# A change to a kernel

A Trainium2 kernel in Tile. Each change is traced through the code before it is run; then its result is given, and at the end why.

## The inputs

From the reference program:

~~~python
D_MODEL = 1024
BATCH = 1
SEQ = 256
DEPTH = 1
N_META = 16
HEAD_DIM = 64
ATTN_HEADS = (D_MODEL // 2) // HEAD_DIM
KV_HEADS = 2
GQA_GROUP = ATTN_HEADS // KV_HEADS
ATTN_WIDTH = ATTN_HEADS * HEAD_DIM
KV_WIDTH = KV_HEADS * HEAD_DIM
LRU_WIDTH = D_MODEL // 2
LRU_BLOCKS = 8
LRU_BLOCK = LRU_WIDTH // LRU_BLOCKS
LRU_C = 8.0
CONV_WIDTH = 4
WINDOW = 128
BLOCK = 128
PAD = BLOCK - N_META
MIX_WIDTH = ATTN_WIDTH + LRU_WIDTH
IN_WIDTH = ATTN_WIDTH + 2 * KV_WIDTH + 2 * LRU_WIDTH
D_FF = 4 * D_MODEL
EPS = 1e-6
NEG = -1e30
HEAD_DIM_2 = 128
N_HEADS_MOBA = 8
N_HEADS_GDN = 8
MOBA_WIDTH = N_HEADS_MOBA * HEAD_DIM_2
GDN_WIDTH = N_HEADS_GDN * HEAD_DIM_2
MOBA_BLOCK = 256
MOBA_TOPK = 3
MOBA_Q_CHUNK = 32
GDN_CHUNK = 64
ROPE_THETA = 10000.0
D_FF_2 = -(-8 * D_MODEL // (3 * 256)) * 256
PLE_DIM = 256
IN_SIZES = (MOBA_WIDTH, MOBA_WIDTH, MOBA_WIDTH, 3 * GDN_WIDTH, GDN_WIDTH,
            N_HEADS_GDN, N_HEADS_GDN, D_MODEL, D_MODEL)
IN_WIDTH_2 = int(sum(IN_SIZES))
def setup_inputs(seed=0):
    out = dict(first_inputs(seed))
    for name, value in second_inputs(seed + 1).items():
        if name != "x":
            out[name + "_2"] = value
    return out
def setup_inputs(seed=0):
    import zlib
    import numpy as np
    out = dict(_drawn_inputs(seed))
    spreads = {}
    factors = {'b_a': 30.738, 'b_x': 8.0, 'attn_sinks': 8.0}
    for name, (base, spread) in spreads.items():
        noise = np.random.default_rng([zlib.crc32(name.encode()), seed]).standard_normal(out[name].shape)
        drawn = base * np.exp(spread * noise) if base else spread * noise
        out[name] = __import__('jax').numpy.asarray(drawn.astype(out[name].dtype))
    for name, factor in factors.items():
        out[name] = (out[name] * factor).astype(out[name].dtype)
    return out
~~~

## The kernel

This version passes the check below. Parts that the changes do not touch are left out, as marked.

~~~python
from contextlib import ExitStack
import numpy as np
import concourse.bass as bass
from concourse import mybir
from concourse._compat import with_exitstack
F32 = mybir.dt.float32
F32R = mybir.dt.float32r
BF16 = mybir.dt.bfloat16
AF = mybir.ActivationFunctionType
ALU = mybir.AluOpType
AX = mybir.AxisListType
PSUM = bass.MemoryType.PSUM
P = 128
D = 1024
KD = D // P
T = 256
NM = 16
GW = 544
TM = T + NM
EPS = 1e-6
NEG = -1e30
NW, NR, NG, TAIL = 9, 3, 38, 5
HOP, AHEAD, SLACK, LEAD, URGENT = 0.2, 1.2, 0.0, 1.4, 2
ADD, SUB, MUL, MAX = ALU.add, ALU.subtract, ALU.mult, ALU.max
CST = {}
_off = 0
for _n, _w in (("mask_a", 144), ("mask_b", 256), ("mask_c", 256), ("mle", 128), ("mgt", 128),
               ("lvl", 3 * 128), ("nsl", 128), ("bd", 128), ("eye", 16), ("tri", 128), ("cos", 256), ("sin", 256)):
    CST[_n] = (_off, _w)
    _off += _w
NCST = _off
VEC = {}
_off = 0
for _n, _w in (("conv_w", 16), ("conv_b", 4), ("b_a", 4), ("b_x", 4), ("lam", 4), ("conv2", 96), ("gdn", 1)):
    VEC[_n] = (_off, _w)
    _off += _w
NVEC = _off
ROWS = {"g_pre_mix": 0, "g_post_mix": 1, "g_pre_ffn": 2, "g_post_ffn": 3, "ln_pre_mix": 4,
        "ln_post_mix": 5, "ln_pre_ffn": 6, "ln_post_ffn": 7, "ln_ple": 8}
WARM = 5
ORDER = "0 1 ga 2 3 pa z gb"
SAME = dict(act=0.1, dve=0.12, pool=0.1, pe=0.0, dma=0.0)
class Clock:
    def __init__(self):
        self.now = dict.fromkeys(("act", "dve", "pool", "pe", "dma"), 0.0)
        self.done, self.read, self.by = {}, {}, {}
        self.bank, self.user = {}, {}
    def of(self, *tiles):
        return max((self.done.get(t.tensor.name, 0.0) for t in tiles), default=0.0)
    def step(self, eng, cost, outs, ins):
        t = self.now[eng]
        for n in ins:
            t = max(t, self.done.get(n, 0.0) + (HOP if self.by.get(n) != eng else SAME[eng]))
            if n in self.bank:
                t = max(t, self.bank[n] if self.user.get(n) != eng else 0.0)
        for n in outs:
            if n in self.bank:
                t = max(t, self.read.get(n, 0.0), self.done.get(n, 0.0) if self.by.get(n) != eng else 0.0)
        end = t + cost
        self.now[eng] = end - 2.0 if eng == "dma" else end
        for n in ins:
            self.read[n] = max(self.read.get(n, 0.0), end)
            if n in self.bank:
                self.bank[n], self.user[n] = end, eng
        for n in outs:
            self.done[n], self.by[n] = end, eng
class Soon(tuple):
    pass
class Timed:
    def __init__(self, clock, eng, name):
        self.clock, self.eng, self.name = clock, eng, name
    def __getattr__(self, op):
        call = getattr(self.eng, op)
        def f(*args, **kw):
            r = call(*args, **kw)
            aps = [(k, x) for k, x in list(enumerate(args)) + list(kw.items()) if hasattr(x, "tensor")]
            outs = [x.tensor.name for k, x in aps if k in (0, "out", "accum_out")]
            ins = [x.tensor.name for k, x in aps if k not in (0, "out", "accum_out")]
            o = args[0] if args else kw["out"]
            n = o.free_size()
            if "dma" in op:
                self.clock.step("dma", 2.0 + 3.1e-6 * n * o.partition_size() * 4, outs, ins)
                return r
            if self.name == "pe":
                if op == "transpose":
                    cost = 0.11
                elif kw["rhs"].dtype == F32R:
                    cost = max(0.104, 0.422e-3 * n)
                else:
                    cost = max(0.207, 1.69e-3 * n)
            elif self.name == "act":
                cost = 0.06 + 0.833e-3 * n + (0.093 if "accum_out" in kw else 0.0)
            elif self.name == "dve":
                m = max(x.free_size() for k, x in aps)
                cost = 0.07 + 1.04e-3 * m + (0.06 if op == "scalar_tensor_tensor" else 0.0)
            else:
                cost = 0.46 if kw.get("op") == ALU.pow else 0.09 + 2.1e-3 * n
            self.clock.step(self.name, cost, outs, ins)
            return r
        return f
@with_exitstack
def griffin_then_moba_gdn_kernel(ctx: ExitStack, tc, a, out):
    nc = tc.nc
    clk = Clock()
    act, dve, pool, pe, dma = (Timed(clk, e, n) for e, n in (
        (nc.scalar, "act"), (nc.vector, "dve"), (nc.gpsimd, "pool"), (nc.tensor, "pe"), (nc.sync, "dma")))
    cp = ctx.enter_context(tc.tile_pool(name="cp", bufs=1))
    wp = ctx.enter_context(tc.tile_pool(name="wp", bufs=NW))
    hp = ctx.enter_context(tc.tile_pool(name="hp", bufs=1))
    pp = ctx.enter_context(tc.tile_pool(name="pp", bufs=8, space=PSUM))
    dp = ctx.enter_context(tc.tile_pool(name="dp", bufs=1, space=bass.MemoryType.DRAM))
    ctx.enter_context(tc.manual_schedule())
    def pt():
        t = pp.tile([P, 512], F32, tag="ps", name="ps")
        clk.bank[t.tensor.name] = 0.0
        return t
    def gt(n=512, dt=F32, nm="g"):
        return hp.tile([P, GW], dt, tag="g", name=nm, bufs=NG)[:, :n]
    def gr(nm="gr"):
        return [gt(dt=F32R, nm=nm) for _ in range(2)]
    def small(nm, shape, bufs=1):
        return hp.tile(list(shape), F32, tag=nm, name=nm, bufs=bufs)
    def a3(ap, n):
        return ap.rearrange("p (a b) -> p a b", a=n)
    def bc4(ap, n=4):
        return ap.unsqueeze(1).to_broadcast([P, n, ap.shape[1]])
    def bcr(ap, n, w=P):
        return ap.unsqueeze(2).to_broadcast([P, n, w])
    def blk(j):
        return slice(j * P, (j + 1) * P)
    def sub(tiles, k):
        if k // 2 >= len(tiles) or tiles[k // 2] is None:
            return None
        return [x[:, (k % 2) * T:(k % 2 + 1) * T] for x in tiles[k // 2]]
    def mm(o, l, r, start=True, stop=True):
        pe.matmul(o, lhsT=l, rhs=r, start=start, stop=stop)
    def mm3(o, l, r, start, stop):
        mm(o, l[0], r[0], start, False)
        mm(o, l[0], r[1], False, False)
        mm(o, l[1], r[0], False, stop)
    def hilo(src, hi, lo, eng=None):
        act.activation(hi, src, AF.Copy)
        (eng or dve).tensor_tensor(lo, src, hi.bitcast(F32), op=SUB)
    def tr4(src):
        ps = pt()
        for j in range(4):
            pe.transpose(ps[:, blk(j)], src[:, blk(j)], ident)
        return ps
    ident = cp.tile([P, P], F32, name="ident")
    cst = cp.tile([P, NCST], F32, name="cst")
    vec = cp.tile([P, NVEC], F32, name="vec")
    bcv = cp.tile([P, 24], F32, name="bcv")
    mhalf = cp.tile([P, 8], F32, name="mhalf")
    ones = cp.tile([P, 1], F32, name="ones")
    def C(n, i=0, w=None):
        o, full = CST[n]
        return cst[:, o + i:o + i + (full if w is None else w)]
    def V(n, i, w=1):
        o, _ = VEC[n]
        return vec[:, o + i:o + i + w]
    jobs, posts, sides = [], [], []
    END = object()
    pos = dict(dma=0, prep=0, base=0, use=0, free=0)
    flat, raws, wts, half, extras, lows = [], {}, {}, [], {}, []
    def job(srcs, fn):
        jobs.append((srcs, fn))
    def weight_dma():
        i = pos["dma"]
        if i < len(flat):
            raws[i] = wp.tile([P, D], F32, tag="raw", name="raw", bufs=NR)
            clk.now["dma"] = max([clk.now["dma"]] + lows[i - NR:i - NR + 1] * (i >= NR))
            dma.dma_start(raws[i], flat[i])
            pos["dma"] += 1
            if i in extras:
                extras[i]()
    def low_eng(i):
        return pool if i < 2 else dve
    def prep():
        i = pos["prep"]
        if not half:
            assert i < pos["free"] + NW
            while pos["dma"] <= i:
                weight_dma()
            half[:] = [wp.tile([P, D], F32R, tag=n, name=n) for n in ("whi", "wlo")]
            hilo(*[x[:, 0:512] for x in [raws[i]] + half], low_eng(i))
            return
        hilo(*[x[:, 512:D] for x in [raws.pop(i)] + half], low_eng(i))
        lows.append(clk.of(half[1]))
        wts[i] = tuple(half)
        half.clear()
        pos["prep"] += 1
        while pos["dma"] < min(len(flat), pos["prep"] + NR):
            weight_dma()
    def arrival():
        return clk.of(raws[pos["prep"]]) if pos["prep"] in raws else 1e9
    def prefetch():
        while pos["prep"] < min(len(flat), pos["free"] + NW) and (
                pos["prep"] < pos["use"] + URGENT or
                max(clk.now["act"], clk.now["dve"], arrival()) < clk.now["pe"] + AHEAD):
            prep()
    def weight(j):
        i = pos["base"] + j
        pos["use"] = max(pos["use"], i + 1)
        while pos["prep"] <= i:
            prep()
        return wts[i]
    def free(j):
        pos["free"] = pos["base"] + j
        for i in [i for i in wts if i < pos["free"]]:
            del wts[i]
    def advance(s):
        y = next(s[1], END)
        if y is END:
            sides.remove(s)
        else:
            s[0] = () if y is None else y if isinstance(y, (tuple, list)) else (y,)
        return y is not END and y is not None
    def side(g, first=False):
        s = [(), g]
        sides.insert(0 if first else len(sides), s)
        advance(s)
    def tick(weights=True):
        for fn in posts[:]:
            posts.remove(fn)
            fn()
        for s in sides[:]:
            while s in sides and clk.of(*s[0]) + HOP <= clk.now["pe"] + (LEAD if isinstance(s[0], Soon) else SLACK):
                if not advance(s):
                    break
        if weights:
            prefetch()
    def idle():
        for fn in posts[:]:
            posts.remove(fn)
            fn()
        ts = [clk.of(*s[0]) + HOP for s in sides]
        if ts:
            i = ts.index(min(ts))
            clk.now["pe"] = max(clk.now["pe"], ts[i])
            advance(sides[i])
        prefetch()
    def run():
        for srcs, _ in jobs:
            flat.extend(srcs)
        for srcs, fn in jobs:
            if pos["base"]:
                tick()
            fn()
            free(len(srcs))
            pos["base"] += len(srcs)
        while posts or sides:
            idle()
    def kview(w, n):
        return [[x[:, i * (D // n):(i + 1) * (D // n)] for i in range(n)] for x in w]
    def gain(n, scale=None, eng=dma):
        t = [gt(nm="gain") for _ in range(2)]
        for j in range(2):
            eng.dma_start(t[j], a["rows"][ROWS[n], j * 512:(j + 1) * 512].partition_broadcast(P))
            if scale is not None:
                pool.tensor_scalar(t[j], t[j], scale, None, op0=MUL)
        return t
    def pow_mhalf(dst, ss, scale, eps, eng):
        r, c = ss.shape
        ms = small("ms", (P, 8), 8)
        eng.tensor_scalar(ms[:r, :c], ss, scale, eps, op0=MUL, op1=ADD)
        pool.tensor_tensor(dst, ms[:r, :c], mhalf[:r, :c], op=ALU.pow)
    def sq_half(ss, j, src):
        r = src.shape[0]
        junk = hp.tile([P, 512], BF16, tag="junk", name="junk", bufs=2)
        act.activation(junk[:r], src, AF.Square, scale=1.0 / 32, accum_out=ss[:r, j:j + 1])
    def rstd(ss, r, eps):
        ms = small("ms", (P, 8), 8)
        dve.scalar_tensor_tensor(ms[:r, 0:1], in0=ss[:r, 0:1], scalar=eps, in1=ss[:r, 1:2], op0=ADD, op1=ADD)
        pool.tensor_tensor(ms[:r, 1:2], ms[:r, 0:1], mhalf[:r, 0:1], op=ALU.pow)
        return ms[:r, 1:2]
    def norm_of(hv, eps=EPS):
        ss = small("ss", (P, 2), 8)
        for j in range(2):
            sq_half(ss, j, hv[j])
        return rstd(ss, hv[0].shape[0], eps)
    def now(g):
        for _ in g:
            pass
    def u_T(us, dst, col):
        r = us[0].shape[0]
        for j in range(2):
            yield us[j]
            ps = a3(pt(), 4)
            for k in range(4):
                pe.transpose(ps[:, k, :r], us[j][:, blk(k)], ident[:r, :r])
            hilo(ps[:, :, :r], dst[0][:, 4 * j:4 * j + 4, col:col + r], dst[1][:, 4 * j:4 * j + 4, col:col + r])
    def uT_tiles():
        return [hp.tile([P, KD, TM], F32R, tag=f"uT{i}", name=f"uT{i}") for i in range(2)]
    def ucol(u, c0, n):
        return lambda k: [x[:, k, c0:c0 + n] for x in u]
    def ws_pair(src, rhs, post):
        st = {}
        def fn(m):
            if m == 0:
                st["ps"] = pt()
            w = kview(weight(0), KD)
            for k in range(KD):
                mm3(st["ps"][:, m * T:(m + 1) * T], [x[k] for x in w], when(lambda: rhs(k)), k == 0, k == KD - 1)
                if k % 2:
                    tick()
            if m == 1:
                posts.append(lambda: post(st["ps"]))
        for m in range(2):
            job([src[m]], lambda m=m: fn(m))
    def ws_one(src, rhs, n, post):
        def fn():
            ps = pt()
            w = kview(weight(0), KD)
            for k in range(KD):
                mm3(ps[:, :n], [x[k] for x in w], rhs()(k), k == 0, k == KD - 1)
                if k % 2:
                    tick()
            posts.append(lambda: post(ps))
        job([src], fn)
    def tok_mm(ps, t, kk, w, u, cols=slice(0, 512)):
        w = kview(w, 2)
        for k in range(2):
            mm3(ps[t][:, 0:cols.stop - cols.start], [x[:, 2 * kk + k, blk(t)] for x in u], [x[k][:, cols] for x in w],
                kk == 0 and k == 0, kk == 3 and k == 1)
            tick()
    def tok_group(src, u, post):
        st = {}
        def fn(kk):
            if kk == 0:
                st["ps"] = [pt(), pt()]
            for t in range(2):
                tok_mm(st["ps"], t, kk, weight(0), u())
                if kk == 3:
                    posts.append(lambda t=t: post(st["ps"], t))
        for kk in range(4):
            job([src[kk]], lambda kk=kk: fn(kk))
    def tok_split(groups, after=None, cut=()):
# ... lines 338 to 340 left out
            def part(g, t, ks):
                u = U.get("next") or U["u"]
                for kk in ks:
                    c = 0
                    for x, n in zip(ps[g][t], widths[g]):
                        cols = slice(c, c + n)
                        tok_mm({t: x}, t, kk, weight(4 * g + kk), u, cols)
                        if kk == 3:
                            posts.append(lambda x=x, cols=cols: groups[g][1]({t: x}, t, *([cols] if cut else [])))
                        c += n
# ... lines 351 to 366 left out
    def when(u):
        while u() is None:
            idle()
        return u()
    def ko1(acc, w, u, j, t, first, last):
        mm3(acc[t][j], [x[:, blk(t)] for x in u], [x[j] for x in w], first, last)
    def ko(acc, src, u, first):
        def fn():
            if first:
                acc[:] = [[pt(), pt()] for t in range(2)]
            w = kview(weight(0), 2)
            for t in range(2):
                for j in range(2):
                    ko1(acc, w, when(u), j, t, first, False)
                    tick()
        job([src], fn)
    ready = {}
    def ko_tail(acc, srcs, us, chain):
        n = len(srcs)
        def fn():
            ready.update({0: False, 1: False})
            fin = set()
            for t in range(2):
                for j in range(2):
                    for i in range(n):
                        ko1(acc, kview(weight(i), 2), when(us[i]), j, t, False, i == n - 1)
                        if t and j:
                            free(i + 1)
                        tick()
                    fin.add((t, j))
                    if j == 0:
                        side(chain(acc, t, fin), True)
        job(list(srcs), fn)
    def chain_norm(g1, hv, eps, g2, dst, raw_T=False):
        def chain(acc, t, fin):
            ss = small("ss", (P, 2), 8)
            m = []
            for j in range(2):
                while (t, j) not in fin:
                    yield
                yield Soon([acc[t][j]])
                m.append(gt(nm="m"))
                sq_half(ss, j, acc[t][j])
                dve.tensor_tensor(m[j], acc[t][j], g1[j], op=MUL)
            yield Soon([ss])
            rs = rstd(ss, P, eps)
            yield Soon([rs])
            s2 = small("ss", (P, 2), 8)
            for j in range(2):
                dve.scalar_tensor_tensor(hv[t][j], in0=m[j], scalar=rs, in1=hv[t][j], op0=MUL, op1=ADD)
                if not raw_T:
                    sq_half(s2, j, hv[t][j])
            us = hv[t]
            if not raw_T:
                yield Soon([s2])
                rs = rstd(s2, P, EPS)
                us = []
                yield Soon([rs])
                for j in range(2):
                    us.append(gt(nm="u"))
                    dve.scalar_tensor_tensor(us[j], in0=hv[t][j], scalar=rs, in1=g2[j], op0=MUL, op1=MUL)
            yield from u_T(us, dst(), t * P)
            ready[t] = True
        return chain
    def softplus(dst, src, n):
        e = small("sp_e", (P, 16))[:, :n]
        act.activation(e, src, AF.Abs)
        act.activation(e, e, AF.Exp, scale=-1.0)
        s = small("sp_s", (P, 16))[:, :n]
        dve.tensor_scalar(s, e, 2.0, None, op0=ADD)
        dve.reciprocal(s, s)
        pool.tensor_tensor(s, s, e, op=MUL)
        s2 = small("sp_s2", (P, 16))[:, :n]
        pool.tensor_tensor(s2, s, s, op=MUL)
        p = small("sp_p", (P, 16))[:, :n]
        pool.tensor_scalar(p, s2, 2.0 / 19, None, op0=MUL)
        for c in (17, 15, 13, 11, 9, 7, 5, 3, 1):
            pool.tensor_scalar(p, p, 2.0 / c, None, op0=ADD)
            pool.tensor_tensor(p, p, s if c == 1 else s2, op=MUL)
        pool.tensor_scalar(s, src, 0.0, None, op0=MAX)
        pool.tensor_tensor(dst, s, p, op=ADD)
    def softmax4(parts, scale, sink, norm):
        mx = small("s_m", (P, 4), 4)
        sm = small("s_r", (P, 8), 4)
        for i, (s, src, mask, red) in enumerate(parts):
            dve.scalar_tensor_tensor(s, in0=src, scalar=scale, in1=mask, op0=MUL, op1=ADD)
            for x, (c0, c1) in red:
                dve.tensor_reduce(mx[:, c0:c1], x, axis=AX.X, op=MAX)
        if sink is not None:
            dve.tensor_tensor(a3(mx, 2), a3(mx, 2), sink, op=MAX)
        dve.tensor_scalar(mx, mx, -1.0, None, op0=MUL)
        yield mx
        for k, x in enumerate(norm):
            act.activation(x, x, AF.Exp, bias=mx[:, k:k + 1], accum_out=sm[:, k:k + 1])
        if sink is not None:
            dve.tensor_tensor(a3(mx, 2), a3(mx, 2), sink, op=ADD)
            act.activation(sm[:, 4:8], mx, AF.Exp)
        yield sm
        if sink is not None:
            dve.tensor_tensor(sm[:, 0:4], sm[:, 0:4], sm[:, 4:8], op=ADD)
        dve.reciprocal(sm[:, 0:4], sm[:, 0:4])
        for k, x in enumerate(norm):
            eng = pool if k < 2 else dve
            eng.tensor_scalar(x, x, sm[:, k:k + 1], None, op0=MUL)
        yield norm
    hh = [hp.tile([P, D], F32, name=f"h{t}") for t in range(2)]
    h = [[x[:, 0:512], x[:, 512:1024]] for x in hh]
    e_d = dp.tile([P, 2048], F32, name="e_d")
    praw = gt()
    wab = [gt() for i in range(2)]
    U = {}
    G = {}
    xmt = wp.tile([P, D], F32, tag="raw", name="xmt", bufs=NR)
    xm = [xmt[:NM, j * 512:(j + 1) * 512] for j in range(2)]
    dma.dma_start(xmt[:33], a["meta"])
    dma.dma_start(hh[0], a["x"][0:P, :])
    dma.dma_start(ident, a["ident"])
    dma.dma_start(praw, a["pT"])
    warm = small("warm", (P, P))
    dve.memset(warm, 1.0)
    dve.memset(mhalf, -0.5)
    dve.memset(ones, 1.0)
    hb, nl, spl, c4 = (small(n, (P, w)) for n, w in (("hb", 8), ("nl", 4), ("spl", 4), ("c4", 8)))
    def lru_consts():
        dve.tensor_scalar(hb, V("b_a", 0, 8), 0.5, None, op0=MUL)
        dve.tensor_scalar(nl, V("lam", 0, 4), -1.0, None, op0=MUL)
        softplus(spl, nl, 4)
        pool.tensor_scalar(c4[:, 0:4], spl, -4.0, None, op0=MUL)
        pool.tensor_scalar(c4[:, 4:8], spl, 4.0, None, op0=MUL)
    def x_dma():
        dma.dma_start(hh[1], a["x"][P:T, :])
    def vec_dma():
        dma.dma_start(vec, a["vec"])
    def attn_dma():
        dma.dma_start(bcv, a["bc"].partition_broadcast(P))
        dma.dma_start(cst[:, :400], a["cst"][:, :400])
    def cst_dma():
        dma.dma_start(cst[:, 400:], a["cst"][:, 400:])
    extras.update({0: x_dma, 1: vec_dma, 3: lambda: dma.dma_start(wab[0], a["wab"][0]), 4: lambda: dma.dma_start(wab[1], a["wab"][1]),
                   7: attn_dma, 20: cst_dma})
    def start():
        u = U["u"] = uT_tiles()
        for _ in range(NR - 1):
            weight_dma()
        gps = [pt(), pt()]
        for _ in range(WARM):
            mm(gps[0][:, 0:P], warm, warm)
        for j in range(2):
            mm(gps[j], warm[32:33, :], xmt[32:33, j * 512:(j + 1) * 512])
        def square(hv):
            ss = small("ss", (P, 2), 8)
            for j in range(2):
                sq_half(ss, j, hv[j])
            return ss
        def scaled(hv, rs):
            r = hv[0].shape[0]
            us = [gt(nm="u")[:r] for j in range(2)]
            for j in range(2):
                dve.scalar_tensor_tensor(us[j], in0=hv[j], scalar=rs, in1=gps[j][:r], op0=MUL, op1=MUL)
            return us
        accs = [[pt(), pt()] for t in range(2)]
        def ple(c, ts):
            for t in ts:
                for j in range(2):
                    ko1(accs, kview(weight(c), 2), [x[:, c * T:(c + 1) * T] for x in pT], j, t, c == 0, c == 1)
        ssm, ss0 = square(xm), square(h[0])
        rsm, rs0 = rstd(ssm, NM, EPS), rstd(ss0, P, EPS)
        pT = gr()
        hilo(praw, *pT, pool)
        us0 = scaled(h[0], rs0)
        usm = scaled(xm, rsm)
        prep()
        weight(0)
        now(u_T(us0, u, NM))
        ss1 = square(h[1])
        now(u_T(usm, u, 0))
        rs1 = rstd(ss1, P, EPS)
        us1 = scaled(h[1], rs1)
        ple(0, (0,))
        weight(1)
        now(u_T(us1, u, NM + P))
        ple(0, (1,))
        prep()
        prep()
        ple(1, (0, 1))
        def spill():
            lru_consts()
            for t in range(2):
                for j in range(2):
                    yield
                    ev = gt(nm="ev")
                    act.activation(ev, accs[t][j], AF.Copy)
                    k = 2 * t + j
                    dma.dma_start(e_d[:, k * 512:(k + 1) * 512], ev)
        side(spill())
    job([a["wple"][0], a["wple"][1]], start)
    w1 = a["w1in"]
    S1 = dict(q=[], kv=[], mix=[None] * 4, lru=[], conv=[])
    def uc(c0, n):
        return lambda k: [x[:, k, c0:c0 + n] for x in U["u"]]
    def kv_post(c, ps):
        t = gt(TM)
        act.activation(t, ps[:, :TM], AF.Copy)
        S1["kv"].append(t)
        if c == 1:
            side(v_tok(t))
    def v_tok(vT):
        yield vT
        ps = pt()
        pe.transpose(ps[:NM, 0:P], vT[:, 0:NM], ident)
        for t in range(2):
            pe.transpose(ps[:, blk(1 + t)], vT[:, NM + t * P:NM + (t + 1) * P], ident)
        vtok = S1["vtok"] = a3(gt(3 * P), 3)
        dve.tensor_copy(vtok[:NM, 0, :], ps[:NM, 0:P])
        dve.tensor_copy(vtok[:, 1:3, :], a3(ps[:, P:3 * P], 2))
    def attn(j):
        qt, kT = S1["q"][j], S1["kv"][0]
        yield qt, kT
        pss = [pt(), pt()]
        for t in range(2):
            for b in range(2):
                r = slice(64 * b, 64 * b + 64)
                c, c0 = (slice(0, 144), 0) if t == 0 else (slice(144, 400), NM)
                mm(pss[b][:, c], qt[r, blk(t)], kT[r, c0:c0 + c.stop - c.start])
        sink = bcv[:, j:j + 5:4].unsqueeze(2).to_broadcast([P, 2, 2])
        s = [gt(400), gt(400)]
        pr = [s[b][:, c] for b in range(2) for c in (slice(0, 144), slice(144, 400))]
        yield from softmax4([(s[b], pss[b][:, 0:400], C("mask_a", 0, 400),
                              [(pr[2 * b + t], (2 * b + t, 2 * b + t + 1)) for t in range(2)]) for b in range(2)],
                            0.125, sink, pr)
        ps = [pt(), pt()]
        pT_ = [gt(), gt()]
        for b in range(2):
            p0, p1 = pr[2 * b:2 * b + 2]
            pe.transpose(ps[0][:, blk(b)], p0[:, NM:144], ident)
            pe.transpose(ps[0][:NM, blk(2 + b)], p0[:, 0:NM], ident)
            for kt in range(2):
                pe.transpose(ps[1][:, blk(2 * b + kt)], p1[:, blk(kt)], ident)
        act.activation(pT_[0][:, 0:T], ps[0][:, 0:T], AF.Copy)
        act.activation(pT_[0][:NM, T:], ps[0][:NM, T:], AF.Copy)
        act.activation(pT_[1], ps[1], AF.Copy)
        while "vtok" not in S1:
            yield
        vtok = S1["vtok"]
        yield [vtok] + pT_
        po = pt()
        for b in range(2):
            r = slice(64 * b, 64 * b + 64)
            def pv(i, k, n=P):
                return pT_[i][:n, blk(k)]
            mm(po[r, 0:P], vtok[:NM, 0, r], pv(0, 2 + b, NM), True, False)
            mm(po[r, 0:P], vtok[:, 1, r], pv(0, b), False, True)
            mm(po[r, P:T], vtok[:, 1, r], pv(1, 2 * b), True, False)
            mm(po[r, P:T], vtok[:, 2, r], pv(1, 2 * b + 1), False, True)
        if S1["mix"][j // 2] is None:
            S1["mix"][j // 2] = gr("mixT")
        hilo(po[:, :T], *sub(S1["mix"], j))
    def q_post(c, ps):
        x = gt()
        act.activation(x, ps, AF.Copy)
        S1["q"] += [x[:, 0:T], x[:, T:2 * T]]
        for m in range(2):
            side(attn(2 * c + m))
    def xr_post(j, ps):
        c, m = divmod(j, 2)
        if m == 0:
            S1["lru"].append(dict(xc=gt(GW), at=gt(GW), m2=gt(GW), th=[gt(GW), gt(GW)]))
        L = S1["lru"][c]
        cols = slice(m * TM, (m + 1) * TM)
        x = L["xc"][:, cols]
        act.activation(x, ps[:, :TM], AF.Identity, scale=V("conv_w", 12 + j), bias=V("conv_b", j))
        for s in (1, 2, 3):
            dve.scalar_tensor_tensor(x[:, s:], in0=ps[:, :TM - s], scalar=V("conv_w", 4 * (3 - s) + j),
                                     in1=x[:, s:], op0=MUL, op1=ADD)
        side(lru_gates(L, j, cols))
    def lru_gates(L, j, cols):
        yield L["xc"]
        pg = []
        for i in range(2):
            pg.append(pt())
            mm(pg[i][:, :TM], wab[i][:, blk(j)], L["xc"][:, cols])
        for i in range(2):
            act.activation(L["th"][i][:, cols], pg[i][:, :TM], AF.Tanh, scale=0.5, bias=hb[:, 4 * i + j:4 * i + j + 1])
        act.activation(L["at"][:, cols], L["th"][0][:, cols], AF.Exp, scale=c4[:, j:j + 1], bias=c4[:, j:j + 1])
        act.activation(L["th"][0][:, cols], L["th"][0][:, cols], AF.Tanh, scale=c4[:, 4 + j:5 + j],
                       bias=c4[:, 4 + j:5 + j])
        if j % 2 == 0:
            return
        yield L["at"], L["th"][0], L["th"][1]
        pool.tensor_tensor(L["m2"], L["at"], L["at"], op=MUL)
# ... lines 657 to 671 left out
    def yr_post(c, ps):
        y, y2 = gt(), gt()
        act.activation(y, ps, AF.Copy)
        act.activation(y2, ps, AF.Square)
        side(rec(c, y, y2))
    def rec(c, y, y2):
# ... lines 678 to 686 left out
        yield S1["lru"][c]["m2"]
        pool.tensor_tensor(a3(y, 2), a3(y, 2), a3(S1["lru"][c]["m2"], 2)[:, :, NM:], op=MUL)
        yield y
        t = gr("mixT")
# ... lines 691 to 696 left out
    for c in range(2):
        ws_pair(w1[6 + 2 * c:8 + 2 * c], uc(NM, T), lambda ps, c=c: q_post(c, ps))
    for c in range(2):
        ws_pair(w1[10 + 2 * c:12 + 2 * c], uc(NM, T), lambda ps, c=c: yr_post(c, ps))
    def gains(*names):
        def load():
            for key, n in names:
                new = gain(n)
                if key in G:
                    G[key][:] = new
                else:
                    G[key] = new
        return load
    def new_u():
        if "next" not in U:
            U["next"] = uT_tiles()
        return U["next"]
    def boundary_chain(eps):
        g1, g2 = [None, None], [None, None]
        return g1, g2, chain_norm(g1, h, eps, g2, new_u)
    def kouter(src, us, chain, load):
        acc = []
        n = len(us)
        for c in range(n - TAIL):
            ko(acc, src[c], us[c], c == 0)
            if c == 0:
                posts_at(load)
        ko_tail(acc, [src[c] for c in range(n - TAIL, n)], us[n - TAIL:], chain)
    def posts_at(fn):
        srcs, body = jobs[-1]
        def wrapped():
            posts.append(fn)
            body()
        jobs[-1] = (srcs, wrapped)
    def load_gains(pairs_):
        def load():
            for dst, n in pairs_:
                dst[:] = gain(n)
        return load
    g1, g2, ch = boundary_chain(EPS)
    kouter(a["w1out"], [lambda c=c: sub(S1["mix"], c) for c in range(8)], ch,
           load_gains([(g1, "g_post_mix"), (g2, "g_pre_ffn")]))
    def hm4(t, r, hms):
        ps = tr4(r)
        for c in range(2):
            hilo(a3(ps[:, c * T:(c + 1) * T], 2), *[a3(x, 2)[:, :, blk(t)] for x in hms[c]])
# ... lines 743 to 746 left out
        def u_of(k):
            return lambda: sub(hms, k)
# ... lines 749 to 762 left out
    def hm_of(r, c, hms):
        t = gr("hm")
        hilo(r, *t)
        hms[c] = t
    def first1(hms):
        def post(ps, t):
            if t == 0:
                hms[0], hms[1] = gr("hm"), gr("hm")
            x = gt()
            act.activation(x, ps[t], AF.Relu)
            dve.tensor_tensor(x, x, x, op=MUL)
            def g_():
                yield x
                hm4(t, x, hms)
            side(g_())
        tok_split([(a["ff1t"][0], post)])
    def up1(c, hms):
        def post(ps):
            r = gt()
            act.activation(r, ps, AF.Relu)
            dve.tensor_tensor(r, r, r, op=MUL)
            hm_of(r, c, hms)
        ws_pair(a["ff1"][2 * c:2 * c + 2], uc(0, T), post)
    g1, g2, ch = boundary_chain(EPS)
    ffn(16, first1, up1, a["ff2"], ch, load_gains([(g1, "g_post_ffn"), (g2, "ln_pre_mix")]))
    beta, hbeta, gl, xx, eg, es = (small(n, (P, 2, 8)) for n in ("beta", "hbeta", "gl", "xx", "eg", "es"))
    glr = [hp.tile([P, 2, 8], F32R, name=f"glr{i}") for i in range(2)]
    mle = hp.tile([P, P], F32R, name="mle")
    nbe, ea, hgn = small("nbe", (P, 8)), small("ea", (P, 8)), small("hgn", (P, 1))
    def f2(ap):
        return ap.rearrange("p a b -> p (a b)")
    def gdn_gates():
        raw = gt(P)
        act.dma_start(raw, a["wba"])
        yield raw
        wba = [x[:, :P] for x in gr()]
        hilo(raw, *wba)
        yield wba
        ps = pt()
# ... lines 802 to 824 left out
        ps = pt()
        mm(ps[:, 0:16], C("mle"), f2(gl))
        mm(ps[:, 16:32], C("mgt"), f2(gl))
        act.activation(f2(eg), ps[:, 0:16], AF.Exp)
        act.activation(f2(es), ps[:, 16:32], AF.Exp)
        dve.scalar_tensor_tensor(nbe, in0=beta[:, 1, :], scalar=-1.0, in1=eg[:, 1, :], op0=MUL, op1=MUL)
    def rope_half(ps, t, dst):
        x = a3(ps[t], 4)
        dve.tensor_tensor(a3(dst, 4), x, bc4(C("cos", t * P, P)), op=MUL)
        tmp = gt()
        for i in range(2):
            dve.tensor_tensor(a3(tmp, 4)[:, :, 64 * i:64 * i + 64], x[:, :, 64 - 64 * i:128 - 64 * i],
                              bc4(C("sin", t * P + 64 * i, 64)), op=MUL)
        pool.tensor_tensor(dst, dst, tmp, op=ADD)
    def moba2(q, k, v, i, dst):
# ... lines 840 to 852 left out
        for t in range(2):
            n = (t + 1) * P
            for b in range(2):
                mm(pss[t][:, b * n:(b + 1) * n], qk[0][:, blk(2 * b + t)], qk[1][:, b * T:b * T + n])
        s = [gt(T), gt()]
        pr = [s[t][:, b * n:(b + 1) * n] for t, n in ((0, P), (1, T)) for b in range(2)]
# ... lines 859 to 871 left out
        for b in range(2):
            mm(po[:, b * T:b * T + P], v[0][:, c[b]], pT_[0][:, blk(b)])
            for kt in range(2):
                mm(po[:, b * T + P:(b + 1) * T], v[kt][:, c[b]], pT_[1][:, blk(2 * b + kt)], kt == 0, kt == 1)
        t = gr("yaT")
        hilo(po, *t)
        dst.append(t)
    S2 = dict(ya=[], yb=[None] * 4, ma=[], gz=[], tgb=[], mg=[], qkv=[{}, {}], f=[None] * 4)
    def tok_post(n, i, ps, t):
        x = S2["qkv"][i].setdefault(n, [None, None])
        x[t] = gt()
        if n == "v":
            act.activation(x[t], ps[t], AF.Copy)
        else:
            rope_half(ps, t, x[t])
        if n == "v" and t == 1:
            grp = [S2["qkv"][i][m] for m in "qkv"]
            for j in range(2):
                side(moba2(*grp, j, S2["ya"]))
            S2["qkv"][i] = None
    def tok_args(n, i):
        return a["w2" + n][i], lambda ps, t: tok_post(n, i, ps, t)
# ... lines 894 to 896 left out
    def tanh_post(lst):
        def post(ps):
            t = gt()
            act.activation(t, ps, AF.Tanh, scale=0.5)
            lst.append(t)
        return post
    def pa_post(c):
        def post(ps):
            dve.scalar_tensor_tensor(S2["ma"][c], in0=S2["ma"][c], scalar=1.0, in1=ps, op0=ADD, op1=MUL)
        return post
    def z_post(ps):
        th = gt()
        act.activation(th, ps, AF.Tanh, scale=0.5)
        dve.scalar_tensor_tensor(th, in0=th, scalar=1.0, in1=ps, op0=ADD, op1=MUL)
        S2["gz"].append(th)
    def pb_post(c):
        def post(ps):
            tg = S2["tgb"][c]
            dve.scalar_tensor_tensor(tg, in0=tg, scalar=1.0, in1=ps, op0=ADD, op1=MUL)
            pool.tensor_tensor(tg, tg, S2["ma"][c], op=ADD)
            def g_():
                yield tg
                t = gr("mgT")
                hilo(tg, *t)
                S2["mg"].append(t)
            side(g_())
        return post
# ... lines 924 to 958 left out
    def flat_rows(sc):
        return sc.rearrange("(j b) (r c) -> (b r) j c", j=4, r=16)
    def gdn(f, p):
# ... lines 962 to 964 left out
        yield sq, k2
        st, rqk, aq = small("st", (P, 8), 2), small("rqk", (P, 8), 2), small("aq", (P, 4), 4)
        ss = pt()
        for j in range(4):
            mm(ss[:, j:j + 1], sq[:, blk(j)], ones)
        kt = tr4(k2)
        dve.tensor_copy(st[:, 0:4], ss[:, 0:4])
# ... lines 972 to 977 left out
        for i in range(2):
            mm(pd, mle, gm[i], i == 0, i == 1)
        dec = gt()
        act.activation(dec, pd, AF.Exp)
# ... lines 982 to 995 left out
        A = gt()
        pg = pt()
        for j in range(4):
            mm(pg[:, blk(j)], knT[:, blk(j)], knT[:, blk(j)])
        for j in range(4):
            dve.scalar_tensor_tensor(A[:, blk(j)], in0=pg[:, blk(j)],
# ... lines 1002 to 1004 left out
        for j in range(4):
            mm(pg[:, blk(j)], q2[:, blk(j)], knT[:, blk(j)])
        at = dec
        dve.tensor_tensor(at, pg, dec, op=MUL)
        def level(lv):
            m = gt()
            pool.tensor_tensor(a3(m, 4), a3(A, 4), bc4(C("lvl", lv * P, P)), op=MUL)
            return m
        sc = [dp.tile([32, T], F32, name=f"sc{p}{i}") for i in range(2)]
        X, Y, W = gt(), gt(), gt()
# ... lines 1015 to 1043 left out
        for lv in range(3):
# ... lines 1045 to 1053 left out
            for j in range(4):
                mm(pq[:, blk(j)], M[:, blk(j)], Y[:, blk(j)])
            Q = gt()
            act.activation(Q, pq, AF.Copy)
            yield X, Q
            py = pt()
            for j in range(4):
                mm(py[:, blk(j)], X[:, blk(j)], Q[:, blk(j)])
            dve.tensor_tensor(Y, Y, py, op=SUB)
        del W, w, cmp
# ... lines 1064 to 1067 left out
        for i in range(2):
            mm(pv[:, blk(i)], Y[:, blk(2 * i)], vb[:, blk(2 * i)])
        for i in range(2):
            pe.transpose(pv[:, blk(2 + i)], knT[:, blk(2 * i)], ident)
# ... lines 1072 to 1075 left out
        for i in range(2):
            mm(pS[:, blk(i)], ks[:, blk(i)], vn[:, blk(2 * i)])
        S = ks[:, T:2 * T]
        act.activation(S, pS[:, 0:T], AF.Copy)
        yield S
        pr = pt()
        for i in range(2):
            mm(pr[:, blk(i)], knT[:, blk(2 * i + 1)], S[:, blk(i)])
        for i in range(2):
            mm(pr[:, blk(2 + i)], q2[:, blk(2 * i + 1)], S[:, blk(i)])
        R = gt()
        for i in range(2):
# ... lines 1088 to 1092 left out
        for i in range(2):
            mm(pv[:, blk(i)], Y[:, blk(2 * i + 1)], R[:, blk(i)])
        act.activation(a3(vn, 4)[:, 1::2, :], a3(pv[:, 0:T], 2), AF.Copy)
        yield vn
        po = pt()
        for j in range(4):
            mm(po[:, blk(j)], atT[:, blk(j)], vn[:, blk(j)])
        o = gt()
        act.activation(a3(o, 4)[:, 0::2, :], a3(po, 4)[:, 0::2, :], AF.Copy)
        dve.tensor_tensor(a3(o, 4)[:, 1::2, :], a3(po, 4)[:, 1::2, :], a3(R[:, T:], 2), op=ADD)
        yield o
        so, ro = small("so", (P, 4), 2), small("ro", (P, 4), 2)
        for j in range(4):
            act.activation(vn[:, blk(j)], o[:, blk(j)], AF.Square, accum_out=so[:, j:j + 1])
        yield so
        dve.tensor_tensor(so, so, aq, op=MUL)
        dve.tensor_tensor(so, so, aq, op=MUL)
        pow_mhalf(ro, so, 1.0 / P, EPS, dve)
        yield ro
        dve.tensor_tensor(ro, ro, aq, op=MUL)
# ... lines 1113 to 1122 left out
    def pairs_of(src, rhs, post, cs=range(4)):
        for c in cs:
            ws_pair(src[2 * c:2 * c + 2], rhs, post(c))
    def qkv_jobs(p):
        for q in range(3):
            ws_pair(a["w2qkv"][6 * p + 2 * q:6 * p + 2 * q + 2], uc(0, T), qkv_post(p, q))
    for part in ORDER.split():
        if part == "ga":
            pairs_of(a["w2ga"], uc(0, T), lambda c: tanh_post(S2["ma"]))
        elif part == "pa":
            pairs_of(a["w2pa"], lambda k: sub(S2["ya"], k), pa_post)
        elif part == "z":
            pairs_of(a["w2z"], uc(0, T), lambda c: z_post)
        elif part == "gb":
            pairs_of(a["w2gb"], uc(0, T), lambda c: tanh_post(S2["tgb"]))
        else:
            qkv_jobs(int(part))
    pairs_of(a["w2pb"], lambda k: sub(S2["yb"], k), pb_post)
    g1, g2, ch = boundary_chain(4 * EPS)
    kouter(a["w2out"], [lambda c=c: sub(S2["mg"], c) for c in range(8)], ch,
           load_gains([(g1, "ln_post_mix"), (g2, "ln_pre_ffn")]))
    def first2(hms):
        st = {}
        def post_g(ps, t):
            x = gt()
            act.activation(x, ps[t], AF.Tanh, scale=0.5)
            dve.scalar_tensor_tensor(x, in0=x, scalar=1.0, in1=ps[t], op0=ADD, op1=MUL)
            st[t] = x
        def post_u(ps, t):
            if t == 0:
                hms[0], hms[1] = gr("hm"), gr("hm")
            dve.tensor_tensor(st[t], st[t], ps[t], op=MUL)
            def g_():
                yield st[t]
                hm4(t, st[t], hms)
            side(g_())
        tok_split([(a["ffgt"][0], post_g), (a["ffut"][0], post_u)])
    def up2(c, hms):
        st = {}
        def post_g(ps):
            r = st["r"] = gt()
            act.activation(r, ps, AF.Tanh, scale=0.5)
            dve.scalar_tensor_tensor(r, in0=r, scalar=1.0, in1=ps, op0=ADD, op1=MUL)
        def post_u(ps):
            r = st["r"]
            dve.tensor_tensor(r, r, ps, op=MUL)
            hm_of(r, c, hms)
        ws_pair(a["ffg"][2 * c:2 * c + 2], uc(0, T), post_g)
        ws_pair(a["ffu"][2 * c:2 * c + 2], uc(0, T), post_u)
    g1 = [None, None]
    E = []
    def load_e():
        load_gains([(g1, "ln_post_ffn")])()
        g = gain("ln_ple", 0.5)
        def g_():
            for t in range(2):
                ev = [gt(nm="e") for j in range(2)]
                for j in range(2):
                    k = 2 * t + j
                    dma.dma_start(ev[j], e_d[:, k * 512:(k + 1) * 512])
                yield ev
                rs = norm_of(ev)
                yield rs
                for j in range(2):
                    dve.scalar_tensor_tensor(ev[j], in0=ev[j], scalar=rs, in1=g[j], op0=MUL, op1=MUL)
                E.append(ev)
        side(g_())
    ffn(11, first2, up2, a["ffdown"], chain_norm(g1, h, 4 * EPS, None, new_u, True), load_e)
    def fin(j):
        def post(ps, t, c):
            r = gt()[:, c]
            act.activation(r, ps[t][:, 0:c.stop - c.start], AF.Tanh, scale=0.5)
            dve.scalar_tensor_tensor(r, in0=r, scalar=1.0, in1=E[t][j][:, c], op0=ADD, op1=MUL)
            (dve if t else pool).tensor_tensor(r, r, h[t][j][:, c], op=ADD)
            dma.dma_start(out[blk(t), j * 512 + c.start:j * 512 + c.stop], r)
        return post
    tok_split([(a["wpg"][j], fin(j)) for j in range(2)], cut=([512], [256, 256]))
    run()
def _ws(w):
    k, n = w.shape
    return np.ascontiguousarray(
        w.reshape(k // P, P, n // P, P).transpose(2, 1, 0, 3)).reshape(n // P, P, k)
def _ko(w):
    return np.ascontiguousarray(w.reshape(w.shape[0] // P, P, w.shape[1]))
def _tok(w):
    k, n = w.shape
    return np.ascontiguousarray(
        w.reshape(4, 2, P, n // 512, 512).transpose(3, 0, 2, 1, 4)).reshape(n // 512, 4, P, 1024)
def _constants():
    i = np.arange(P)
    c = {}
    q, k = i[:, None], i[None, :]
    c["mask_a"] = np.concatenate([np.where(q - np.arange(NM)[None, :] < P - NM, 0.0, NEG),
                                  np.where(k <= q, 0.0, NEG)], axis=1)
    c["mask_b"] = np.concatenate([np.where(k > q, 0.0, NEG), np.where(k <= q, 0.0, NEG)], axis=1)
    c["mask_c"] = np.concatenate([np.zeros((P, P)), np.where(k <= q, 0.0, NEG)], axis=1)
    c["mle"] = (q <= k) * 1.0
    c["mgt"] = (q > k) * 1.0
    c["lvl"] = np.concatenate([((q >> (s + 1)) == (k >> (s + 1))) & ((q >> s) & 1 == 1) & ((k >> s) & 1 == 0)
                               for s in (4, 5, 6)], axis=1) * 1.0
    c["bd"] = ((q >> 4) == (k >> 4)) * 1.0
    c["nsl"] = c["bd"] * (q > k) * -1.0
    c["eye"] = ((q & 15) == np.arange(16)[None, :]) * 1.0
    c["tri"] = (k <= q) * 1.0
    inv = np.float32(1.0) / np.float32(10000.0) ** (np.arange(0, P, 2, dtype=np.float32) / np.float32(P))
    ang = np.arange(T, dtype=np.float32)[:, None] * inv.astype(np.float32)[None, :]
    cos, sin = np.cos(ang), np.sin(ang)
    c["cos"] = np.concatenate([cos, cos], 1).reshape(2, P, P).transpose(1, 0, 2).reshape(P, 2 * P)
    c["sin"] = np.concatenate([-sin, sin], 1).reshape(2, P, P).transpose(1, 0, 2).reshape(P, 2 * P)
    return np.ascontiguousarray(np.concatenate([c[n] for n in CST], axis=1).astype(np.float32))
def layout(inp):
    inp = {k: np.asarray(v) for k, v in inp.items()}
    o = {}
    o["x"] = np.ascontiguousarray(inp["x"][0])
    o["meta"] = np.concatenate([inp["meta_tokens"], np.zeros((16, D), np.float32), inp["g_pre_mix"]])
    w = inp["w_in"][0]
    qp = [w[:, 64 * hd:64 * (hd + 1)] for j in range(4) for hd in (j, 4 + j)]
    o["w1in"] = _ws(np.concatenate([w[:, 768:1280], w[:, 512:768]] + qp + [w[:, 1280:1792]], axis=1))
    w = inp["w_out"][0]
    qp = [w[64 * hd:64 * (hd + 1)] for j in range(4) for hd in (j, 4 + j)]
    o["w1out"] = _ko(np.concatenate(qp + [w[512:]], axis=0))
    o["ff1"], o["ff1t"] = _ws(inp["w_ff1"][0]), _tok(inp["w_ff1"][0][:, :512])
    o["ff2"] = _ko(inp["w_ff2"][0])
    wab = np.zeros((P, 8, P), np.float32)
    for i, n in enumerate(("w_a", "w_x")):
        for b in range(8):
            r = 64 * (b % 2)
            wab[r:r + 64, 4 * i + b // 2, r:r + 64] = inp[n][0, b]
    o["wab"] = np.ascontiguousarray(wab.reshape(P, 2, 512).transpose(1, 0, 2))
    w = inp["w_in_2"][0]
    o["w2q"], o["w2k"], o["w2v"] = (_tok(w[:, i * D:(i + 1) * D]) for i in range(3))
    g = w[:, 3072:6144].reshape(D, 3, 4, 256).transpose(0, 2, 1, 3).reshape(D, 3072)
    o["w2qkv"] = _ws(g)
    o["w2z"] = _ws(w[:, 6144:7168])
    o["wba"] = np.ascontiguousarray(w[:, 7168:7184].reshape(8, P, 16).transpose(1, 0, 2)).reshape(P, P)
    o["w2ga"], o["w2gb"] = _ws(w[:, 7184:8208]), _ws(w[:, 8208:9232])
    o["w2pa"], o["w2pb"] = _ws(inp["w_proj_a_2"][0]), _ws(inp["w_proj_b_2"][0])
    o["w2out"] = _ko(inp["w_out_2"][0])
    o["ffg"], o["ffu"] = _ws(inp["w_ffn_gate_2"][0]), _ws(inp["w_ffn_up_2"][0])
    o["ffgt"], o["ffut"] = _tok(inp["w_ffn_gate_2"][0][:, :512]), _tok(inp["w_ffn_up_2"][0][:, :512])
    o["ffdown"] = _ko(inp["w_ffn_down_2"][0])
    o["wple"] = _ko(inp["w_ple_2"][0])
    o["wpg"] = _tok(inp["w_ple_gate_2"][0])
    o["pT"] = np.ascontiguousarray(inp["p_2"][0, 0].T.reshape(2, P, T).transpose(1, 0, 2)).reshape(P, 512)
    def cols(v, n):
        return v.reshape(-1, n, P).transpose(2, 0, 1).reshape(P, -1)
    c2 = inp["conv_w_2"][0].reshape(4, 24, P).transpose(2, 1, 0).reshape(P, 96)
    o["vec"] = np.ascontiguousarray(np.concatenate(
        [cols(inp["conv_w"][0], 4)] + [cols(inp[n][0], 4) for n in ("conv_b", "b_a", "b_x", "lru_lambda")] + [c2, inp["gdn_norm_2"][0][:, None]], 1))
    o["bc"] = np.concatenate([inp["attn_sinks"][0], inp["a_log_2"][0], inp["dt_bias_2"][0]])
    o["rows"] = np.concatenate([inp[n] for n in (
        "g_pre_mix", "g_post_mix", "g_pre_ffn", "g_post_ffn", "ln_pre_mix_2", "ln_post_mix_2",
        "ln_pre_ffn_2", "ln_post_ffn_2", "ln_ple_2")], axis=0)
    o["cst"] = _constants()
    o["ident"] = np.eye(P, dtype=np.float32)
    return o
def kernel(**inputs):
    import concourse.bacc as bacc
    import concourse.tile as tile
    from concourse.bass_utils import run_bass_kernel_spmd
    nc = bacc.Bacc("TRN2", target_bir_lowering=False, num_devices=1)
    arrays, aps = {}, {}
    for name, arr in layout(inputs).items():
        arrays["in_" + name] = arr
        aps[name] = nc.dram_tensor("in_" + name, arr.shape, F32, kind="ExternalInput").ap()
    out = nc.dram_tensor("out_0", (T, D), F32, kind="ExternalOutput").ap()
    with tile.TileContext(nc) as tc:
        griffin_then_moba_gdn_kernel(tc, aps, out)
    r = run_bass_kernel_spmd(nc, [arrays], core_ids=[0])
    return r.results[0]["out_0"].reshape(1, T, D)
~~~

## The check

Each version is built for the chip and then run in the instruction-level simulator with its race detector on. The run must end, and the outputs must be finite and agree with the reference within bounds. A version can fail by a data race, a semaphore race, a deadlock, NaN or inf, wrong values, a read of memory that it has not written, or a refusal by the build. The simulator fills memory that was never written with NaN and refuses most reads of bytes that still belong to an earlier tile. Tile gives a tile its slot at its first write; tiles of one tag take their slots in the order in which the code first writes them, while other ready work may be reordered; a deadlock over slots is found when the kernel is built.

## Change 1, to the kernel above

~~~diff
--- before.py
+++ after.py
@@ -37,7 +37,7 @@
 NVEC = _off
 ROWS = {"g_pre_mix": 0, "g_post_mix": 1, "g_pre_ffn": 2, "g_post_ffn": 3, "ln_pre_mix": 4,
         "ln_post_mix": 5, "ln_pre_ffn": 6, "ln_post_ffn": 7, "ln_ple": 8}
-WARM = 5
+WARM, KEEP = 5, 4
 ORDER = "0 1 ga 2 3 pa z gb"
 SAME = dict(act=0.1, dve=0.12, pool=0.1, pe=0.0, dma=0.0)
 class Clock:
@@ -476,13 +476,16 @@
     wab = [gt() for i in range(2)]
     U = {}
     G = {}
-    xmt = wp.tile([P, D], F32, tag="raw", name="xmt", bufs=NR)
+    xmt = wp.tile([P, D], F32, tag="wlo", name="xmt")
     xm = [xmt[:NM, j * 512:(j + 1) * 512] for j in range(2)]
-    dma.dma_start(xmt[:33], a["meta"])
+    grow = wp.tile([P, D], F32, tag="whi", name="grow")
+    dve.memset(grow, 0.0)
+    dma.dma_start(xmt[:NM], a["meta"])
     dma.dma_start(hh[0], a["x"][0:P, :])
+    dma.dma_start(grow[0:1], a["rows"][0:1, :])
     dma.dma_start(ident, a["ident"])
     dma.dma_start(praw, a["pT"])
-    warm = small("warm", (P, P))
+    warm = gt(P, nm="warm")
     dve.memset(warm, 1.0)
     dve.memset(mhalf, -0.5)
     dve.memset(ones, 1.0)
@@ -506,13 +509,17 @@
                    7: attn_dma, 20: cst_dma})
     def start():
         u = U["u"] = uT_tiles()
-        for _ in range(NR - 1):
+        for _ in range(NR):
             weight_dma()
         gps = [pt(), pt()]
+        accs = [[pt(), pt()] for t in range(2)]
         for _ in range(WARM):
             mm(gps[0][:, 0:P], warm, warm)
         for j in range(2):
-            mm(gps[j], warm[32:33, :], xmt[32:33, j * 512:(j + 1) * 512])
+            mm(gps[j], warm, grow[:, j * 512:(j + 1) * 512])
+        def keep(n):
+            for _ in range(n):
+                mm(accs[1][1][:, 0:P], warm, warm)
         def square(hv):
             ss = small("ss", (P, 2), 8)
             for j in range(2):
@@ -524,7 +531,6 @@
             for j in range(2):
                 dve.scalar_tensor_tensor(us[j], in0=hv[j], scalar=rs, in1=gps[j][:r], op0=MUL, op1=MUL)
             return us
-        accs = [[pt(), pt()] for t in range(2)]
         def ple(c, ts):
             for t in ts:
                 for j in range(2):
@@ -534,15 +540,15 @@
         pT = gr()
         hilo(praw, *pT, pool)
         us0 = scaled(h[0], rs0)
-        usm = scaled(xm, rsm)
         prep()
         weight(0)
+        keep(KEEP)
         now(u_T(us0, u, NM))
-        ss1 = square(h[1])
-        now(u_T(usm, u, 0))
-        rs1 = rstd(ss1, P, EPS)
+        usm = scaled(xm, rsm)
+        rs1 = rstd(square(h[1]), P, EPS)
         us1 = scaled(h[1], rs1)
         ple(0, (0,))
+        now(u_T(usm, u, 0))
         weight(1)
         now(u_T(us1, u, NM + P))
         ple(0, (1,))
@@ -1234,7 +1240,7 @@
     inp = {k: np.asarray(v) for k, v in inp.items()}
     o = {}
     o["x"] = np.ascontiguousarray(inp["x"][0])
-    o["meta"] = np.concatenate([inp["meta_tokens"], np.zeros((16, D), np.float32), inp["g_pre_mix"]])
+    o["meta"] = np.ascontiguousarray(inp["meta_tokens"])
     w = inp["w_in"][0]
     qp = [w[:, 64 * hd:64 * (hd + 1)] for j in range(4) for hd in (j, 4 + j)]
     o["w1in"] = _ws(np.concatenate([w[:, 768:1280], w[:, 512:768]] + qp + [w[:, 1280:1792]], axis=1))
~~~

### Trace

1. The hunks, in order.
 - Constants: `WARM, KEEP = 5, 4` adds one name.
 - Preamble: `xmt` goes from tag "raw" (bufs NR=3) to tag "wlo" (bufs NW=9). A new `grow` [128,1024] F32 takes tag "whi". `dve.memset(grow, 0.0)` is added, the meta DMA shrinks to 16 rows, a new DMA fills `grow[0:1]`, and `warm` goes from its own tag to tag "g" (NG=38).
 - `start`, first part: NR instead of NR-1 weight DMAs, `accs` created earlier, the gain matmul now with K=128 from `grow`, and a new `keep`.
 - The old `accs` line is removed.
 - Order in `start`: `usm` is scaled after the transposes of `us0`, and `u_T(usm...)` comes after `ple(0, (0,))`.
 - `layout`: "meta" is only the meta tokens.

2. Shapes of the new DMAs. "meta" was meta tokens, 16 zero rows and one gain row read through `xmt[:33]`, so the tokens are 16 rows. Now `xmt[:NM]` and `a["meta"]` are both [16,1024]. `a["rows"][0:1, :]` is row `ROWS["g_pre_mix"]` = 0, and `o["rows"]` starts with `g_pre_mix`, so `grow[0:1]` receives the same 1024 gains that row 32 of `xmt` used to hold. No use of `xmt[32:33]` remains in the printed lines: `xm` slices `:NM` only.

3. Is every byte of `grow` written before PE reads it? `dve.memset(grow, 0.0)` writes all 128 partitions and 1024 columns; the DMA then overwrites partition 0. The two writes overlap, DVE first and then the sync queue. Tile tracks write-after-write by access history and emits the wait, and the matmul waits on both. No NaN from unwritten rows.

4. The broadcast itself. `mm(gps[j], warm, grow[:, j*512:(j+1)*512])` contracts 128 partitions: out[m,n] = sum over p of 1.0·grow[p,n] = gain[n] + 127 zeros, on all 128 output partitions. The result equals the old K=1 product. Both operands are F32 in SBUF starting at partition 0, and the output is 512 fp32, exactly one bank, which is the limit in the Trainium skill's PSUM page. `start=True` comes by default, so the warm-up sums left in `gps[0][:, 0:P]` are overwritten, not added to.

5. `warm` as `gt(P, nm="warm")`: a [128,128] slice of a 544-wide tile. `dve.memset(warm, 1.0)` writes exactly the slice read by the matmuls; columns 128 to 543 are never read. In the wrapper, `.tensor.name` and `free_size()` are taken from slices elsewhere too, for example `dve.tensor_tensor(x, x, x, op=MUL)` on `gt()`.
 Slots of "g" in `start`: warm 1, praw 1, wab 2 (written later), pT 2, us0 2, usm 2, us1 2, then `ev`. That is about a dozen against 38. The last access to `warm` is in `keep`, before the first `u_T`, so its slot goes back before any dense phase.

6. Suspicion: does a Python name that lives for the whole kernel (`warm`, `xmt`, `grow`) hold a slot? If it did, "whi" and "wlo" would fall to 8 slots while `prep` assumes `i < pos["free"] + NW`. The release depends on a tile's accessors, not on names. The earlier version gives an independent count: `xmt` sat in "raw" with 3 slots, its name lived on in `start`'s closure, and after weight 0 was prepared raws 1, 2 and 3 were all written before raw 1 was consumed. Three raws needed all 3 slots, so the slot of `xmt` had to be back by its last access. The suspicion closes on access-based release.

7. "whi"/"wlo" by count. `grow` and `xmt` are the first writes of these tags. In `start`: `prep()` and `weight(0)` make pair 0, `weight(1)` pair 1, the two later `prep()` calls pair 2. That is 1+3 = 4 of 9 slots. `run` calls `tick` only `if pos["base"]`, and `start` calls neither `tick` nor `idle`, so no prefetch runs before or inside `start`. After `free(2)` and `base`=2, prefetch may prepare up to index 10, and the live ones are 2 to 10, nine pairs. By then the last read of `grow` (gain matmuls) and the last read of `xmt` (`scaled(xm, rsm)`) precede in code, so all nine slots can be had. F32 and F32R both take 4 bytes, so the tags keep their size, and each later weight tile is written whole by `hilo` before being read.

8. "raw" with three DMAs in `start`. `weight_dma` runs for i = 0, 1, 2 into three free slots, with `x_dma` after i=0 and `vec_dma` after i=1. For i<3, `lows[...] * (i >= NR)` is empty. `weight(0)` ends with prep=1, and the loop `while pos["dma"] < ... pos["prep"] + NR` issues raw 3, which reuses the slot of raw 0 after both halves of `hilo` have read it, then `wab[0]`. Pair 1 gives raw 4 and `wab[1]`; pair 2 gives raw 5. Live raws are never above 3.

9. PSUM slots, with `accs` created earlier. Slots come at the first write. Order: gps[0], gps[1], accs[1][1] (by `keep`), two banks of `u_T(us0)`, accs[0][0], accs[0][1], two of `u_T(usm)`, two of `u_T(us1)`, accs[1][0]. Even holding both gps and both current transposes, the peak before accs[1][0] is 2+1+2+2 = 7 of 8. The last read of `gps` is `us1`, which comes before `u_T(usm)`, so more room is free later, and accs[1][0] finds a bank.

10. Does `keep` spoil a sum? It writes four `start=True` products (value 128) into `accs[1][1][:, 0:P]`. Later `ple(0, (1,))` calls `ko1(..., c == 0, c == 1)` with first=True, and `mm3` passes `start` to its first matmul over all 512 columns. By the Trainium skill's PSUM page, `first_mm` clears the bank's bits for the written quadrants and overwrites. Both writers are TensorE, whose matmuls complete in program order. No other group is open in that bank between them, and nothing reads it before `spill`. The partial sums in `accs[0]` lie in other banks.

11. Moved reads. `rsm` is computed with `rs0` as before, and `usm` reads `xm`, `rsm` and `gps[j][:16]` later, with `gps` still unchanged. `square(h[1])` needs `x_dma`, issued right after raw 0. `ple(0, (0,))` uses `weight(0)` (present in `wts` until `free(2)`) and `pT`, written earlier. `u_T(usm, u, 0)` fills columns 0 to 15, still inside `start`, before any job reads `uT`; `u_T(us0)` fills 16 to 143 and `us1` 144 to 271.

12. Can the queues form a cycle? PE: warm-ups and `keep` need only `warm`; the gain matmuls need `grow`, whose DMA waits only for a DVE memset issued at the head. DVE's `scaled(h[0])` waits for the gain matmuls and `rs0`; PE's transposes wait for it. On the sync queue the first waiting slot is raw 3, and raw 0's readers need no DMA queued behind raw 3. Nothing before raw 0's readers in DVE, ACT or Pool order needs a DMA queued behind raw 3: `wab` and later loads are read only by later jobs, and the "g" tiles first written there (`pT`, `us0`) come ahead of `wab[0]`. No cycle appears.

13. Space: the private 512-byte `warm` tile goes and no tag grows, so the total shrinks. The changed cost clock can alter the interleaving of later side work, parts of which lie in left-out lines (`ffn`, `tok_split`, `rec`, `moba2`); these cannot be tested from here, and none of the changed names occurs in the printed parts after `start`.

14. Weighing. No certain fault was met. The riskiest new access is the `keep` write into `accs[1][1]`, closed by `c == 0` as the start flag of the first matmul in `ple`; next is the borrowed "wlo" slot of `xmt`, closed by its last read in `scaled(xm, rsm)` inside `start`. What remains is the shift in slot timing of later phases. The forecast is a pass.

Verdict before the run: it passes the check (chance of passing: 90 in 100).

### Result

The version passed the check.

## Why change 1 passed

A near version deadlocked:

~~~text
DeadlockException: Deadlock detected!
Tile raw_164 (needed by I-165, InstDMACopy from kernel.py::75) is waiting for a slot of tag 'raw' (without tag= or offset=, a tile's tag is its name) of pool 'wp' (bufs=3); all of that tag's slots are held by raw_116, raw_162, xmt_83.
If the tiles on a line above must be live at the same time, raise bufs= for their tag or give some of them another tag.
  line 1295, in kernel: with tile.TileContext(nc) as tc:
~~~

From that version to this one:

~~~diff
--- before.py
+++ after.py
@@ -477,5 +477,5 @@
     U = {}
     G = {}
-    xmt = wp.tile([P, D], F32, tag="raw", name="xmt", bufs=NR)
+    xmt = wp.tile([P, D], F32, tag="wlo", name="xmt")
     xm = [xmt[:NM, j * 512:(j + 1) * 512] for j in range(2)]
     grow = wp.tile([P, D], F32, tag="whi", name="grow")
@@ -510,5 +510,5 @@
     def start():
         u = U["u"] = uT_tiles()
-        for _ in range(NR - 1):
+        for _ in range(NR):
             weight_dma()
         gps = [pt(), pt()]
~~~

The weakest place is the life of `xmt`. This change moves `usm = scaled(xm, rsm)`, its last reader, from before `prep()` and `weight(0)` to after `now(u_T(us0, u, NM))`.

Inside `weight(0)` the second `prep()` sets `pos["prep"]` to 1, and `while pos["dma"] < min(len(flat), pos["prep"] + NR)` asks for raws up to index 3. Raws 1, 2 and 3 are then live together: three tiles, all of tag "raw" with its 3 slots. An `xmt` still in that tag is a fourth.

The near version had exactly that. Its message says `raw_164`, needed by I-165, an InstDMACopy, waits while `raw_116`, `raw_162` and `xmt_83` hold all three. They are likely raws 3, 1 and 2. The reader that releases `xmt_83`, `scaled(xm, rsm)`, stands later in the code than that DMA, and it cannot run before it: its own `usm` tiles take their "g" slots after `wab[0]`, whose DMA stands behind raw 3 on the sync queue under `manual_schedule()`.

The line that prevents it is `xmt = wp.tile([P, D], F32, tag="wlo", name="xmt")`: "wlo" has 9 slots and `start` first-writes only three weight pairs, so with `xmt` 4 are used. In the earlier passing kernel `xmt` was in "raw" too, protected by `usm` being scaled before `prep()`.

Two rules decide, that a tile keeps its tag's slot until its last access and that tiles of one tag take their slots in the order of their first writes; the message shows the held slots, the code the order.

The trace in hindsight. The forecast was right. Steps 6, 7 and 8 decided it: step 6 found that raws 1, 2 and 3 need all 3 slots, so `xmt` must be gone by then; step 7 counted 1+3 = 4 of 9 "wlo" slots; step 8 kept the live raws at 3. The trace did not say outright that the moved `usm` line made the old tag unsafe, which the near run shows.

The pass settles the doubts of steps 6, 9 and 12 for the build: the slots are released, the PSUM banks suffice and no cycle appears. Step 13 left the later phases in left-out lines unjudged; the simulator run passed there, and a chip run is not run.

To carry over. When a change moves the last read of a tile that borrows a slot of a rotating tag, count that tag's tiles live at every refill between the old place and the new one. If the refill already needs all the slots and the last read cannot run before it, keep that read ahead of the refill, raise `bufs=` for the tag or give the borrowed tile another tag.
